# A change to a kernel

A Trainium2 kernel in raw Bass for eight cores. Each change is traced through the code before it is run; then its result is given, and at the end why.

## The inputs

From the reference program:

~~~python
D_MODEL = 4096
BATCH = 1
SEQ = 8192
DEPTH = 1
MIX_WIDTH = D_MODEL
D_A = MIX_WIDTH // 2
D_B = MIX_WIDTH - D_A
HEAD_DIM_A = 128
N_HEADS_A = D_A // HEAD_DIM_A
CHUNK = 128
CONV_W = 3
N_CONV_GROUPS = 16
IN_COLS = 2 * D_A + 3 * D_B
D_FF = ((8 * D_MODEL // 3 + 255) // 256) * 256
EPS = 1e-6
kernel_name = "hybrid_gmlp_shortconv_layer"
def setup_inputs(seed: int = 0) -> dict:
    key = jax.random.key(seed)
    ks = jax.random.split(key, 18)
    f32 = jnp.float32
    nrm = lambda k, shape, s: jax.random.normal(k, shape, f32) * s
    L = DEPTH
    return {
        "x": jax.random.normal(ks[0], (BATCH, SEQ, D_MODEL), f32),
        "mix_norm_g": 1.0 + nrm(ks[1], (L, D_MODEL), 0.02),
        "w_in": nrm(ks[2], (L, D_MODEL, IN_COLS), D_MODEL ** -0.5),
        "ln_v_g": 1.0 + nrm(ks[3], (L, D_A), 0.02),
        "ln_v_b": nrm(ks[4], (L, D_A), 0.02),
        "w_spatial": nrm(ks[5], (L, N_HEADS_A, CHUNK, CHUNK), 0.5 * CHUNK ** -0.5),
        "b_spatial": 1.0 + nrm(ks[6], (L, N_HEADS_A, CHUNK), 0.02),
        "conv_w": nrm(ks[7], (L, CONV_W, D_B), CONV_W ** -0.5),
        "out_norm_a_g": 1.0 + nrm(ks[8], (L, D_A), 0.02),
        "out_norm_b_g": 1.0 + nrm(ks[9], (L, D_B), 0.02),
        "w_out": nrm(ks[10], (L, MIX_WIDTH, D_MODEL), MIX_WIDTH ** -0.5),
        "ffn_norm_g": 1.0 + nrm(ks[11], (L, D_MODEL), 0.02),
        "w_gate": nrm(ks[12], (L, D_MODEL, D_FF), D_MODEL ** -0.5),
        "w_up": nrm(ks[13], (L, D_MODEL, D_FF), D_MODEL ** -0.5),
        "w_down": nrm(ks[14], (L, D_FF, D_MODEL), D_FF ** -0.5),
        "final_norm_g": 1.0 + nrm(ks[15], (D_MODEL,), 0.02),
    }
~~~

## The kernel

This version passes the check below. Parts that the changes do not touch are left out, as marked.

~~~python
import numpy as np
from contextlib import ExitStack
import concourse.bass as bass
import concourse.mybir as mybir
from concourse.bass_utils import run_bass_kernel_spmd
F32 = mybir.dt.float32
BF16 = mybir.dt.bfloat16
AF = mybir.ActivationFunctionType
ALU = mybir.AluOpType
AX = mybir.AxisListType
EPS = 1e-6
T = 1024
TH = 512
SMAX = 4
# ... lines 15 to 17 left out
BLK = 128 * 128
class Cfg:
    def __init__(self, D=4096, NHA=16, NCB=16, F=11008, NCORES=8, ksub=(4, 4, 4, 4)):
        self.D, self.NHA, self.NCB, self.F, self.NCORES = D, NHA, NCB, F, NCORES
        self.KT = D // 128
        self.KP = self.KT // 2
        self.FP = F // 256
        self.DA, self.DB = NHA * 128, NCB * 128
        self.QA, self.QB = NHA // 2, NCB // 2
        self.QIN = 2 * self.QA + 3 * self.QB
        self.QD = self.KT // 2
        self.ksub = ksub
        assert sum(ksub) == self.KP and self.QA + self.QB == self.KP
        o = 0
        self.c_gmix = o; o += self.KT
        self.c_gffn = o; o += self.KT
        self.c_gfin = o; o += self.KT
        self.c_lnvg = o; o += NHA
        self.c_lnvb = o; o += NHA
        self.c_gy = o; o += NHA + NCB
        self.c_cw = o; o += 3 * NCB
        self.NCOLS = o
class _Op:
    __slots__ = ("eng", "emit", "deps", "raw", "is_dma", "key", "done", "n_dma")
class Sched:
    ENGS = ("pe", "act", "dve", "pool", "sp")
    def __init__(self):
        self.ops = []
        self.lastw = {}
        self.readers = {}
        self.cnt = {e: 0 for e in self.ENGS}
        self.dcnt = {}
    def add(self, eng, emit, reads=(), writes=(), dma_key=None, n_dma=1):
        idx = len(self.ops)
        deps, raw = set(), set()
        for r in reads:
            if r in self.lastw:
                deps.add(self.lastw[r]); raw.add(self.lastw[r])
            if r[0] == "P":
                for rd in self.readers.get(r, ()):
                    if self.ops[rd].eng != eng:
                        deps.add(rd)
        for w in writes:
            if w in self.lastw:
                deps.add(self.lastw[w]); raw.add(self.lastw[w])
            deps.update(self.readers.get(w, ()))
        op = _Op()
        op.eng, op.emit, op.is_dma, op.key, op.n_dma = eng, emit, dma_key is not None, dma_key, n_dma
        keep = set()
        for d in deps:
            dop = self.ops[d]
            if dop.is_dma:
                keep.add(d)
            elif dop.eng == eng and not op.is_dma:
                if eng != "pe":
                    keep.add(d)
            else:
                keep.add(d)
        op.deps = keep
        if op.is_dma:
            self.dcnt[dma_key] = self.dcnt.get(dma_key, 0) + n_dma
            op.done = ("d:" + dma_key, 16 * self.dcnt[dma_key])
        else:
            self.cnt[eng] += 1
            op.done = ("e:" + eng, self.cnt[eng])
        for r in reads:
            self.readers.setdefault(r, []).append(idx)
        for w in writes:
            self.lastw[w] = idx
            self.readers[w] = []
        self.ops.append(op)
        return idx
# ... lines 90 to 93 left out
    def emit(self, eng_name, eng, sems):
        known = {}
        for op in self.ops:
# ... lines 97 to 103 left out
            for s, v in waits.items():
                if known.get(s, 0) >= v:
                    continue
                eng.wait_ge(sems[s], v)
                known[s] = v
            res = op.emit(eng)
            if op.is_dma:
                assert len(res) == op.n_dma
                for ins in res:
                    ins.then_inc(sems[op.done[0]], 16)
            else:
                res.then_inc(sems[op.done[0]], 1)
PORDER = (1, 5, 4, 2, 3, 6, 7)
# ... lines 117 to 125 stand in the diff
        return 7 * len(self.subs)
def window_starts(cfg):
    n = 3 * cfg.QD
    return [cfg.FP * i // n for i in range(n + cfg.QD + 1)]
# ... lines 130 to 132 left out
def build_program(cfg):
    c = cfg
    D, KT, KP, FP, NHA, NCB = c.D, c.KT, c.KP, c.FP, c.NHA, c.NCB
    nc = bass.Bass("TRN2", target_bir_lowering=False)
    x_d = nc.dram_tensor("xt", [D, T], F32, kind="ExternalInput").ap()
# ... lines 138 to 142 left out
    win_d = nc.dram_tensor("w_in", [c.QIN, KP * 4 * BLK], F32, kind="ExternalInput").ap()
    wout_d = nc.dram_tensor("w_out", [c.QD, KP * 4 * BLK], F32, kind="ExternalInput").ap()
    wg_d = nc.dram_tensor("w_gate", [FP, KP * 4 * BLK], F32, kind="ExternalInput").ap()
    wu_d = nc.dram_tensor("w_up", [FP, KP * 4 * BLK], F32, kind="ExternalInput").ap()
# ... lines 147 to 149 left out
    x2_d = nc.dram_tensor("x2_s", [D, T], F32, kind="Internal").ap()
    h_d = nc.dram_tensor("h_s", [KP, 128, 7 * TH], BF16, kind="Internal").ap()
    a_d = nc.dram_tensor("a_s", [FP, 128, 7 * TH], BF16, kind="Internal").ap()
    def pair_view(t_d, i):
        return t_d[i * 256:(i + 1) * 256, :].rearrange("(k p) t -> p k t", p=128)
    es = ExitStack()
    with es:
# ... lines 157 to 160 left out
        WV = sb("WV", [128, NVAR, 7 * SMAX * 128], BF16)
        CB0 = sb("CB0", [128, 2, T], F32)
        CB1 = sb("CB1", [128, 2, T], F32)
        MX = sb("MX", [128, 2, T + 2], F32)
        Z = sb("Z", [128, 3, T], F32)
        SS = sb("SS", [128, 2, T], F32)
        RR = sb("RR", [128, T], F32)[:]
        COLS = sb("COLS", [128, c.NCOLS], F32)
        IDF = sb("IDF", [128, 128], F32)
        ONESF = sb("ONESF", [128, 128], F32)
        EPSC = sb("EPSC", [128, 1], F32)
        ST = sb("ST", [128, 2, 16], F32)
        SX = sb("SX", [128, 40], F32)
        HVF = sb("HV", [128, max(128, 8 * KP)], BF16)
        CH = sb("CH", [128, 4], F32)
        PS = es.enter_context(nc.psum_tensor("PS", [128, 8, 512], F32))
        HV = HVF[:, 0:8 * KP].rearrange("p (a b c) -> p a b c", b=4, c=2)
        ONESB = HVF[:, 0:128]
        CBF = [CB0, CB1]
        MXF = MX[:].rearrange("p a b -> p (a b)")
        PB0 = MXF[:, 0:2 * T].rearrange("p (k t) -> p k t", t=T)
        MR = ["M0", "M1", "M2", "M3"]
# ... lines 183 to 185 left out
        CBS = Zf[:, 1024:1024 + NHA * 128].rearrange("p (h t) -> p h t", t=128)
        RA, RB, R2 = Z[:, 0, :], Z[:, 1, :], Z[:, 2, :]
        RAR, RBR, R2R, RRR = ["Z0", "Z1"], ["Z2", "Z3"], ["Z4", "Z5"], ["R0", "R1"]
        SACC = SS[:, 0, :]
        SSR = ["S0", "S1", "SQ0", "SQ1"]
        xb = AP[:].bitcast(F32)
        def slot(s):
            return AP[:, s * 7 * TH:(s + 1) * 7 * TH].rearrange("p (v t) -> p v t", t=TH)
        def slot_res(s, v):
            return "A%d" % (7 * s + v)
        def kbuf(o):
            return (xb[:, o * 256:o * 256 + 2 * T].rearrange("p (k t) -> p k t", t=T),
# ... lines 198 to 203 stand in the diff
        def blocks(r):
            f = len(r) // 4
            return [list(r[f * i:f * (i + 1)]) for i in range(4)]
        sch = Sched()
        units = []
        def weight_tiles(n):
            q, k = units[n]
            s = q.subs[k]
            off = (q.pair0 + sum(q.subs[:k])) * 4 * BLK
            return s, q.src[q.qi, off:off + s * 4 * BLK].rearrange("(p f) -> p f", p=128)
        def emit_wdma(n):
            if n >= len(units):
                return
            s, src = weight_tiles(n)
# ... lines 218 to 228 left out
        def emit_prep(n):
# ... lines 230 to 233 left out
            U = WV[:, v, :].rearrange("p (b f) -> p b f", f=SMAX * 128)[:, :, 0:w]
# ... lines 235 to 244 left out
        def emit_xform(src, src_res, dst, dst_res, pool=()):
            S = src.rearrange("p k (m t) -> p k m t", t=TH)
            S4 = src.rearrange("p k (m t) -> p (k m) t", t=TH)
            sr = blocks(src_res)
            src_res = list(src_res)
            two = {0: (0, 1, ALU.add), 1: (2, 3, ALU.add), 2: (0, 2, ALU.subtract), 3: (1, 3, ALU.subtract),
                   4: (0, 3, ALU.add)}
            def one(eng, v):
                a, b, op = two[v]
                sch.add(eng, lambda e: e.tensor_tensor(out=dst[:, v, :], in0=S4[:, a, :], in1=S4[:, b, :], op=op),
                        reads=sr[a] + sr[b], writes=[dst_res(v)])
            for v in pool:
                one("pool", v)
            if 4 not in pool:
                one("dve", 4)
            sch.add("act", lambda e: e.copy(out=dst[:, 5:7, :], in_=S4[:, 0:4:3, :]),
                    reads=src_res, writes=[dst_res(5), dst_res(6)])
            sch.add("dve", lambda e: e.tensor_tensor(out=dst[:, 2:4, :], in0=S[:, 0], in1=S[:, 1], op=ALU.subtract),
                    reads=src_res, writes=[dst_res(2), dst_res(3)])
            if 0 not in pool and 1 not in pool:
                sch.add("dve", lambda e: e.tensor_tensor(out=dst[:, 0:2, :], in0=S[:, :, 0, :], in1=S[:, :, 1, :],
                                                         op=ALU.add),
                        reads=src_res, writes=[dst_res(0), dst_res(1)])
            else:
                for v in (0, 1):
                    if v not in pool:
                        one("dve", v)
# ... lines 272 to 274 left out
        def emit_pe(n):
# ... lines 276 to 279 left out
            U = WV[:, v, :].rearrange("p (b f) -> p b f", f=SMAX * 128)[:, :, 0:w]
            p0 = sum(q.subs[:k])
            sl = [q.slots[p0 + i] for i in range(s)]
            first, last = k == 0, k == len(q.subs) - 1
            def group(p, idx):
                b = p - 1
                def f(e):
                    r = None
                    for i in idx:
                        r = e.matmul(out=bank(b), lhsT=U[:, WSEL[p], i * 128:(i + 1) * 128],
                                     rhs=slot(sl[i])[:, XSEL[p], :],
                                     start=(first and i == 0), stop=(last and i == s - 1))
                    return r
                sch.add("pe", f, reads=["U%d.%d" % (v, WSEL[p])] + [slot_res(sl[i], XSEL[p]) for i in idx],
                        writes=["P%d" % b])
            if q.entry is not None:
                for i in range(s):
                    if n < len(units[0][0].subs) and i == s // 2:
                        prep_to(n + 1 if not last else n + 2)
# ... lines 299 to 308 stand in the diff
                def h(e):
# ... lines 310 to 338 stand in the diff
                r = "%s.%d" % (rname, 2 * n + m)
                sch.add("pool", lambda e, v=v, m=m: e.tensor_tensor(out=v, in0=v, in1=R[:, m * TH:(m + 1) * TH],
                                                                    op=ALU.mult),
                        reads=[r, rres[m]], writes=[r])
# ... lines 343 to 373 stand in the diff
                    out=src[:, k, :], in0=src[:, k, :], scalar=col(gcol + k), in1=R, op0=ALU.mult, op1=ALU.mult),
                    reads=sres[k * len(sres) // 2:(k + 1) * len(sres) // 2] + ["COLS"] + rres,
                    writes=sres[k * len(sres) // 2:(k + 1) * len(sres) // 2])
        quads = []
        tail = []
        def add_quad(q):
            quads.append(q)
            return q
        def place():
            for i, q in enumerate(quads):
                for idx, fn in post_tasks.get(i, ()):
# ... lines 385 to 396 left out
        def later(idx, fn):
            post_tasks.setdefault(len(quads) - 1, []).append((idx, fn))
# ... lines 399 to 477 left out
        def tok_finish():
            RT = SX[:, NTK:NTK + 8]
            sch.add("dve", lambda e: e.tensor_reduce(out=RT, in_=SX[:, 0:NTK].rearrange("p (b q) -> p b q", q=4),
                                                     axis=AX.X, op=ALU.add), reads=["SX"], writes=["RT"])
# ... lines 482 to 502 left out
        def halo_rest():
# ... lines 504 to 508 left out
            sch.add("act", lambda e: e.activation(out=HR, in_=bank(7)[:, 0:2], func=AF.Sqrt, bias=EPSC[:, 0:1],
                                                  scale=1.0 / D),
                    reads=["P7", "EPSC"] + HM, writes=HM)
            sch.add("dve", lambda e: e.reciprocal(out=HR, in_=HR), reads=HM, writes=HM)
            sch.add("dve", lambda e: e.tensor_tensor(
                out=XS, in0=XH, in1=col(c.c_gmix, KT).unsqueeze(2).broadcast_to([128, KT, 2]), op=ALU.mult),
                reads=HM + ["COLS"], writes=HM)
            sch.add("dve", lambda e: e.tensor_tensor(
                out=XS, in0=XS, in1=HR.unsqueeze(1).broadcast_to([128, KT, 2]), op=ALU.mult), reads=HM, writes=HM)
            XSP = XS.rearrange("p (i k) j -> p i k j", k=2)
            sch.add("dve", lambda e: e.tensor_copy(out=HV[:, :, 0, :], in_=XSP[:, :, 1, :]), reads=HM, writes=["HV"])
            sch.add("dve", lambda e: e.tensor_tensor(out=HV[:, :, 1, :], in0=XSP[:, :, 0, :], in1=XSP[:, :, 1, :],
                                                     op=ALU.subtract), reads=HM, writes=["HV"])
# ... lines 522 to 528 stand in the diff
            if i == 0:
                for t in range(3):
                    tok_load(t)
            g = c.c_gmix + 2 * i
            sch.add("act", lambda e: e.mul(out=v[:, 0, :], in_=v[:, 0, :], mul=col(g)),
                    reads=r[0:len(r) // 2] + ["COLS"], writes=r[0:len(r) // 2])
            sch.add("pool", lambda e: e.tensor_scalar(out=v[:, 1, :], in0=v[:, 1, :], scalar1=col(g + 1), scalar2=None,
                                                      op0=ALU.mult),
                    reads=r[len(r) // 2:] + ["COLS"], writes=r[len(r) // 2:])
            q = len(r) // 4
            S = v.rearrange("p k (m t) -> p k m t", t=TH)
            S4 = v.rearrange("p k (m t) -> p (k m) t", t=TH)
            dst = slot(i)
# ... lines 542 to 564 left out
        S2T, RST = ST[:, 0, :], ST[:, 1, :]
        GVT = MXF[:, 0:16 * 128].rearrange("p (b d) -> p b d", d=128)
        VLN = CB0[:].rearrange("p a b -> p (a b)")[:, 0:1024].bitcast(BF16).rearrange("p (b d) -> p b d", d=128)
        def v_turn(r):
            n, m = r // 2, r % 2
            def f(e):
                o = None
                for b in range(4):
                    o = e.matmul(out=bank(7)[:, b * 128:(b + 1) * 128],
                                 lhsT=CB0[:, n, m * TH + b * 128:m * TH + (b + 1) * 128], rhs=IDF[:],
                                 start=True, stop=True)
                return o
            sch.add("pe", f, reads=["C0.%d" % r, "IDF"], writes=["P7"])
# ... lines 578 to 591 stand in the diff
            sch.add("dve", lambda e: e.reciprocal(out=RST, in_=RST), reads=["st3"], writes=["st3"])
        def v_scale(r):
# ... lines 594 to 613 stand in the diff
                    reads=cres("C1"), writes=["Y%d" % pair], dma_key="sy")
        def mul_c1(src, res, n):
            r = ["C1.%d" % (2 * n), "C1.%d" % (2 * n + 1)]
            sch.add("dve", lambda e: e.tensor_tensor(out=CB1[:, n, :], in0=CB1[:, n, :], in1=src[:, n, :], op=ALU.mult),
# ... lines 618 to 654 stand in the diff
            cb = 2 * j + n
            w = lambda kk: col(c.c_cw + kk * NCB + cb)
            t1 = CB0[:, n, :]
            tr = ["C0.%d" % (2 * n), "C0.%d" % (2 * n + 1)]
            for kk in (1, 2):
                sch.add("dve", lambda e, kk=kk: e.scalar_tensor_tensor(
                    out=t1, in0=MX[:, n, kk:T + kk], scalar=w(kk), in1=t1, op0=ALU.mult, op1=ALU.add),
                    reads=MR + ["COLS"] + tr, writes=tr)
        def conv0(j, n):
            cb = 2 * j + n
            tr = ["C0.%d" % (2 * n), "C0.%d" % (2 * n + 1)]
            sch.add("act", lambda e: e.mul(out=CB0[:, n, :], in_=MX[:, n, 0:T], mul=col(c.c_cw + cb)),
                    reads=MR + ["COLS"], writes=tr)
        def r_square():
# ... lines 669 to 679 stand in the diff
            later(6, lambda j=j: conv(j, 0))
# ... lines 681 to 695 stand in the diff
        ysrc[KP - 1] = (CB1[:], cres("C1"))
        if KP == 16:
            ysrc[13], ysrc[14] = (PB0, MR), (CB0[:], cres("C0"))
        def load_y(i):
            v, r = ysrc[i]
            sch.add("sp", lambda e: [e.dma_start(out=v, in_=pair_view(y_d, i))], reads=["Y%d" % i], writes=r,
                    dma_key="x%d" % i)
        def free_after(q):
            res, busy, p = [], set(q.slots), 0
            for s in q.subs:
# ... lines 706 to 711 left out
        fr = free_after(qb_last)
        todo = list(range(min(KP - 1, 13)))
        for k in range(len(qb_last.subs)):
            now = [i for i in todo if set(range(8 * (i + 1) // 7, (8 * (i + 1) + 7) // 7 + 1)) <= fr[k] or k == len(fr) - 1]
            todo = [i for i in todo if i not in now]
            if KP == 16 and k == 2:
                now.append(13)
            qb_last.after[k] = [lambda i=i: load_y(i) for i in now]
        def entry_y(i):
            v, r = ysrc[i]
            if i == 2 and KP == 16:
                load_y(14)
            if i == c.QA:
# ... lines 725 to 742 stand in the diff
        VO = Zf[:, 0:7 * TH // 2].bitcast(BF16)
        VO3 = VO.rearrange("p (v t) -> p v t", t=TH)
        vo_res = lambda v: "Z%d" % (v // 2)
        def gain(dst, dres, b, j, n):
            sch.add("act", lambda e: e.mul(out=dst[:, n, :], in_=CBF[b][:, n, :], mul=col(c.c_gffn + 2 * j + n)),
                    reads=["C%d.%d" % (b, 2 * n), "C%d.%d" % (b, 2 * n + 1), "COLS"], writes=dres[2 * n:2 * n + 2])
        def store_h(j):
            sch.add("pool", lambda e: [e.dma_start(out=h_d[j], in_=VO)], reads=ZR[0:4], writes=["H%d" % j], dma_key="sh")
        def load_h(i):
            sch.add("sp", lambda e: [e.dma_start(out=AP[:, i * 7 * TH:(i + 1) * 7 * TH], in_=h_d[i])],
# ... lines 753 to 779 stand in the diff
                    now = [i for i in todo if i in fr[k]]
                    todo = [i for i in todo if i not in now]
                    q.after[k] = [lambda i=i: load_h(i) for i in now]
        AV = MXF[:, 0:7 * TH // 2].bitcast(BF16)
        AV3 = AV.rearrange("p (v t) -> p v t", t=TH)
        def a_mul():
            for n in range(2):
                r = ["C1.%d" % (2 * n), "C1.%d" % (2 * n + 1)]
                sch.add("dve", lambda e, n=n: e.tensor_tensor(out=CB1[:, n, :], in0=CB1[:, n, :], in1=CB0[:, n, :],
                                                              op=ALU.mult),
                        reads=r + cres("C0")[2 * n:2 * n + 2], writes=r)
        def store_a(j):
            sch.add("pool", lambda e: [e.dma_start(out=a_d[j], in_=AV)], reads=["AV%d" % v for v in range(7)],
                    writes=["D%d" % j], dma_key="sa")
        def m_claim(a, b):
# ... lines 795 to 810 stand in the diff
        W = window_starts(c)
        def load_a(pos):
            s = pos % RING
            sch.add("sp", lambda e: [e.dma_start(out=AP[:, s * 7 * TH:(s + 1) * 7 * TH], in_=a_d[pos % FP])],
                    reads=["D%d" % (pos % FP)], writes=[slot_res(s, v) for v in range(7)], dma_key="v%d" % s)
        q = quads[-1]
        fr = free_after(q)
        npos = min(RING, FP)
        todo = list(range(npos))
        late = []
        for k in range(len(q.subs)):
            now = [i for i in todo if i in fr[k] or k == len(fr) - 1]
            todo = [i for i in todo if i not in now]
            q.after[k] = [lambda i=i: load_a(i) for i in now if i != FP - 1]
            late += [i for i in now if i == FP - 1]
        for i in late:
            later(9, lambda i=i: load_a(i))
        nd = 3 * c.QD
        loaded = npos
        for n in range(nd):
# ... lines 831 to 845 stand in the diff
                while loaded < need:
                    new.append(loaded)
                    loaded += 1
                assert loaded >= min(hi, W[nd - 1 + c.QD])
# ... lines 850 to 858 stand in the diff
            fsrc[i] = kbuf(8 * i)
        def load_f(i):
            v, r = fsrc[i]
            sch.add("sp", lambda e: [e.dma_start(out=v, in_=pair_view(x2_d, i))], reads=["X%d" % i], writes=r,
                    dma_key="x%d" % i)
        fr = free_after(q)
        todo = list(range(KP - 2))
        forder = [KP - 2]
        for k in range(len(q.subs)):
            now = [i for i in todo if set(range(8 * i // 7, (8 * i + 7) // 7 + 1)) <= fr[k] or k == len(fr) - 1]
            todo = [i for i in todo if i not in now]
# ... lines 870 to 873 left out
        for q in quads:
            for k in range(len(q.subs)):
                units.append((q, k))
        emit_setup()
        prep_to(0)
        nfirst = len(quads[0].subs)
        for n in range(len(units)):
            q, k = units[n]
            if n >= nfirst:
                prep_to(n + 2)
            emit_pe(n)
            for f in q.after.get(k, ()):
# ... lines 886 to 906 stand in the diff
        for n in sch.sem_names():
            sems[n] = es.enter_context(nc.semaphore(n.replace(":", "_")))
        with nc.allow_low_precision("bf16 matmul operands, fp32 PSUM accumulation"):
# ... lines 910 to 928 left out
def pack_down(w, cfg):
    W = window_starts(cfg)
    rows = []
    for j in range(cfg.QD):
        subs = [s for p in range(3) for s in window_subs(W[(p + 1) * cfg.QD + j] - W[p * cfg.QD + j])]
# ... lines 934 to 936 left out
    return np.ascontiguousarray(np.concatenate(rows, axis=0))
# ... lines 938 to 945 left out
    return np.ascontiguousarray(np.concatenate(parts, axis=1), dtype=np.float32)
# ... lines 947 to 972 left out
        halo = np.zeros((2, c.D), np.float32)
# ... lines 974 to 982 left out
def kernel(x, mix_norm_g, w_in, ln_v_g, ln_v_b, w_spatial, b_spatial, conv_w,
# ... lines 984 to 986 left out
    B, S, D = x.shape
# ... lines 988 to 1002 left out
    res = run_bass_kernel_spmd(nc, in_maps, core_ids=list(range(cfg.NCORES)))
    out = np.concatenate([np.asarray(r["out"]).T for r in res.results], axis=0)
    return np.ascontiguousarray(out).reshape(B, S, D).astype(np.float32)
~~~

## The check

Each version is built for the chip and then run in the instruction-level simulator with its race detector on. The run must end, and the outputs must be finite and agree with the reference within bounds. A version can fail by a data race, a semaphore race, a deadlock, NaN or inf, wrong values, a read of memory that it has not written, or a refusal by the build. The simulator fills memory that was never written with NaN and refuses most reads of bytes that still belong to an earlier tile.

## Change 1, to the kernel above

~~~diff
--- before.py
+++ after.py
@@ -117,9 +117,9 @@
 WSEL = {5: 0, 2: 1, 6: 2, 7: 3, 1: 4, 3: 5, 4: 6}
 XSEL = {6: 0, 7: 1, 4: 2, 3: 3, 1: 4, 2: 5, 5: 6}
 class Quad:
-    def __init__(self, src, qi, subs, slots, post, halo=None, entry=None, pair0=0):
+    def __init__(self, src, qi, subs, slots, steps, post=None, halo=None, entry=None, pair0=0):
         self.src, self.qi, self.subs, self.slots = src, qi, subs, slots
-        self.post, self.halo, self.entry, self.pair0 = post, halo, entry, pair0
+        self.steps, self.post, self.halo, self.entry, self.pair0 = steps, post, halo, entry, pair0
         self.tasks = []
         self.after = {}
     def groups(self):
@@ -198,6 +198,7 @@
                     ["A%d" % (o + j) for j in range(8)])
         def bank(b):
             return PS[:, b, :]
+        HALO = bank(7)[:, 508:512]
         col = lambda a, n=1: COLS[:, a:a + n]
         def cres(rname):
             return ["%s.%d" % (rname, i) for i in range(4)]
@@ -299,10 +300,14 @@
                     q.entry(p0 + i)
                     for p in PORDER:
                         group(p, [i])
+                        if last and i == s - 1:
+                            q.steps[p]()
                     run_tasks(q, 7 * k + 7 * (i + 1) / s)
             else:
                 for g, p in enumerate(PORDER):
                     group(p, range(s))
+                    if last:
+                        q.steps[p]()
                     run_tasks(q, 7 * k + g + 1)
             if q.halo is not None:
                 hb = ((5, 0, 0), (3, 1, 0), (2, 2, 2), (4, 3, 2))
@@ -310,29 +315,36 @@
                     r = None
                     for i in range(s):
                         for m, (p, hv, o) in enumerate(hb):
-                            r = e.matmul(out=bank(7)[:, o:o + 2], lhsT=U[:, WSEL[p], i * 128:(i + 1) * 128],
+                            r = e.matmul(out=HALO[:, o:o + 2], lhsT=U[:, WSEL[p], i * 128:(i + 1) * 128],
                                          rhs=HV[:, p0 + i, hv, :],
                                          start=(first and i == 0 and m == 0), stop=False, skip_group_check=True)
                     return r
-                sch.add("pe", h, reads=["U%d.%d" % (v, WSEL[p]) for p in (2, 3, 4, 5)] + ["HV"], writes=["P7"])
+                sch.add("pe", h, reads=["U%d.%d" % (v, WSEL[p]) for p in (2, 3, 4, 5)] + ["HV"],
+                        writes=["P7h", "P7"] if first else ["P7h"])
         BORD = ((1, 0), (0, 1), (1, 1), (0, 0))
-        def emit_combine(dst, rname):
+        def combine_steps(dst, rname):
             C = lambda n, m: dst[:, n, m * TH:(m + 1) * TH]
             R = lambda n, m: "%s.%d" % (rname, 2 * n + m)
-            for p, n, m in ((1, 1, 1), (5, 0, 1), (4, 1, 0)):
-                sch.add("act", lambda e, p=p, n=n, m=m: e.copy(out=C(n, m), in_=bank(p - 1)),
-                        reads=["P%d" % (p - 1)], writes=[R(n, m)])
+            def cp(p, n, m):
+                sch.add("act", lambda e: e.copy(out=C(n, m), in_=bank(p - 1)), reads=["P%d" % (p - 1)], writes=[R(n, m)])
             def tt(n, m, a, ar, b, br, op):
                 sch.add("dve", lambda e: e.tensor_tensor(out=C(n, m), in0=a, in1=b, op=op),
                         reads=[ar, br], writes=[R(n, m)])
-            tt(0, 0, C(1, 1), R(1, 1), C(0, 1), R(0, 1), ALU.subtract)
-            tt(0, 0, C(0, 0), R(0, 0), C(1, 0), R(1, 0), ALU.subtract)
-            tt(1, 0, bank(1), "P1", C(1, 0), R(1, 0), ALU.subtract)
-            tt(1, 1, C(1, 1), R(1, 1), bank(1), "P1", ALU.subtract)
-            tt(0, 1, bank(2), "P2", C(0, 1), R(0, 1), ALU.add)
-            tt(1, 1, bank(2), "P2", C(1, 1), R(1, 1), ALU.add)
-            tt(1, 1, bank(5), "P5", C(1, 1), R(1, 1), ALU.add)
-            tt(0, 0, bank(6), "P6", C(0, 0), R(0, 0), ALU.add)
+            def s5():
+                cp(5, 0, 1)
+                tt(0, 0, C(1, 1), R(1, 1), C(0, 1), R(0, 1), ALU.subtract)
+            def s4():
+                cp(4, 1, 0)
+                tt(0, 0, C(0, 0), R(0, 0), C(1, 0), R(1, 0), ALU.subtract)
+            def s2():
+                tt(1, 0, bank(1), "P1", C(1, 0), R(1, 0), ALU.subtract)
+                tt(1, 1, C(1, 1), R(1, 1), bank(1), "P1", ALU.subtract)
+            def s3():
+                tt(0, 1, bank(2), "P2", C(0, 1), R(0, 1), ALU.add)
+                tt(1, 1, bank(2), "P2", C(1, 1), R(1, 1), ALU.add)
+            return {1: lambda: cp(1, 1, 1), 5: s5, 4: s4, 2: s2, 3: s3,
+                    6: lambda: tt(1, 1, bank(5), "P5", C(1, 1), R(1, 1), ALU.add),
+                    7: lambda: tt(0, 0, bank(6), "P6", C(0, 0), R(0, 0), ALU.add)}
         def pool_mul(dst, rname, R, rres, blocks=BORD):
             for n, m in blocks:
                 v = dst[:, n, m * TH:(m + 1) * TH]
@@ -343,31 +355,33 @@
         def act_fn(dst, rname, n, func):
             r = ["%s.%d" % (rname, 2 * n), "%s.%d" % (rname, 2 * n + 1)]
             sch.add("act", lambda e: e.activation(out=dst[:, n, :], in_=dst[:, n, :], func=func), reads=r, writes=r)
-        acc = {"first": [True, True], "ring": 0}
-        def emit_square(src, res, n, m, eng="pool"):
-            k = acc["ring"]
-            acc["ring"] = 1 - k
-            sq = SS[:, 1, k * TH:(k + 1) * TH]
-            sch.add("act", lambda e: e.activation(out=sq, in_=src[:, n, m * TH:(m + 1) * TH], func=AF.Square),
-                    reads=[res[2 * n + m]], writes=["SQ%d" % k])
-            a = SACC[:, m * TH:(m + 1) * TH]
-            if acc["first"][m]:
-                sch.add(eng, lambda e: e.tensor_copy(out=a, in_=sq), reads=["SQ%d" % k], writes=["S%d" % m])
-                acc["first"][m] = False
+        acc = {"first": True}
+        SQ = SS[:, 1, :]
+        def emit_square(src, res, n, dve=False):
+            rd = list(res[2 * n:2 * n + 2])
+            if acc["first"]:
+                sch.add("act", lambda e: e.activation(out=SACC, in_=src[:, n, :], func=AF.Square),
+                        reads=rd, writes=["S0", "S1"])
+                acc["first"] = False
+                return
+            sch.add("act", lambda e: e.activation(out=SQ, in_=src[:, n, :], func=AF.Square), reads=rd, writes=["SQ0", "SQ1"])
+            if dve:
+                sch.add("dve", lambda e: e.tensor_tensor(out=SACC, in0=SACC, in1=SQ, op=ALU.add),
+                        reads=["SQ0", "SQ1", "S0", "S1"], writes=["S0", "S1"])
             else:
-                sch.add(eng, lambda e: e.tensor_tensor(out=a, in0=a, in1=sq, op=ALU.add),
-                        reads=["SQ%d" % k, "S%d" % m], writes=["S%d" % m])
+                sch.add("pool", lambda e: [e.dma_start(out=SACC, in_=SQ, accum_op=ALU.add)],
+                        reads=["SQ0", "SQ1", "S0", "S1"], writes=["S0", "S1"], dma_key="qa")
         def emit_rms(dst, dres, scale):
             for m in range(2):
                 sl = slice(m * TH, (m + 1) * TH)
                 sch.add("pe", lambda e, sl=sl: e.matmul(out=bank(7), lhsT=ONESF[:], rhs=SACC[:, sl], start=True, stop=True),
-                        reads=["S%d" % m, "ONESF"], writes=["P7"])
+                        reads=["S%d" % m, "ONESF"], writes=["P7", "P7h"])
                 sch.add("act", lambda e, sl=sl: e.activation(out=dst[:, sl], in_=bank(7), func=AF.Sqrt,
                                                              bias=EPSC[:, 0:1], scale=scale),
                         reads=["P7", "EPSC"], writes=[dres[m]])
                 sch.add("dve", lambda e, sl=sl: e.reciprocal(out=dst[:, sl], in_=dst[:, sl]),
                         reads=[dres[m]], writes=[dres[m]])
-            acc["first"] = [True, True]
+            acc["first"] = True
         def emit_norm(src, sres, gcol, R, rres):
             for k in range(2):
                 sch.add("dve", lambda e, k=k: e.scalar_tensor_tensor(
@@ -522,7 +536,6 @@
             sch.add("dve", lambda e: e.tensor_copy(out=HV[:, :, 2, :], in_=XSP[:, :, 0, :]), reads=HM, writes=["HV"])
             sch.add("dve", lambda e: e.tensor_tensor(out=HV[:, :, 3, :], in0=XSP[:, :, 1, :], in1=XSP[:, :, 0, :],
                                                      op=ALU.subtract), reads=HM, writes=["HV"])
-            acc["ring"] = 0
         TPP = -(-NTK // KP)
         def entry_mix(i):
             v, r = xsrc[i]
@@ -578,14 +591,10 @@
             sch.add("act", lambda e: e.copy(out=GVT[:, 4 * r:4 * r + 4, :],
                                             in_=bank(7).rearrange("p (b d) -> p b d", d=128)),
                     reads=["P7"], writes=["M%d" % r])
-            k = acc["ring"]
-            acc["ring"] = 1 - k
-            sq = SS[:, 1, k * TH:(k + 1) * TH]
-            sch.add("act", lambda e: e.activation(out=sq, in_=GVT[:, 4 * r:4 * r + 4, :].rearrange("p b d -> p (b d)"),
-                                                  func=AF.Square), reads=["M%d" % r], writes=["SQ%d" % k])
-            sch.add("dve", lambda e: e.tensor_reduce(out=S2T[:, 4 * r:4 * r + 4],
-                                                     in_=sq.rearrange("p (b d) -> p b d", d=128),
-                                                     axis=AX.X, op=ALU.add), reads=["SQ%d" % k], writes=["st2"])
+            for b in range(4):
+                sch.add("act", lambda e, b=b: e.activation(
+                    out=CB0[:, n, m * TH + b * 128:m * TH + (b + 1) * 128], in_=GVT[:, 4 * r + b, :], func=AF.Square,
+                    accum_out=S2T[:, 4 * r + b:4 * r + b + 1]), reads=["M%d" % r], writes=["C0.%d" % r, "st2"])
         def v_norm():
             sch.add("act", lambda e: e.activation(out=RST, in_=S2T, func=AF.Sqrt, bias=EPSC[:, 0:1], scale=1.0 / 128),
                     reads=["st2", "EPSC"], writes=["st3"])
@@ -594,20 +603,21 @@
             for b in range(4 * r, 4 * r + 4):
                 sch.add("act", lambda e, b=b: e.mul(out=VLN[:, b, :], in_=GVT[:, b, :], mul=RST[:, b:b + 1]),
                         reads=["M%d" % r, "st3"], writes=["C0.%d" % (r // 2)])
-        def v_mix(j, r):
-            n, m = r // 2, r % 2
+        def v_mix(j, b0, nb):
+            n, r = b0 // 8, b0 // 4
             h = 2 * j + n
             def f(e):
                 o = None
-                for b in range(4):
-                    o = e.matmul(out=bank(7)[:, b * 128:(b + 1) * 128], lhsT=VLN[:, 4 * r + b, :],
+                for b in range(nb):
+                    o = e.matmul(out=bank(7)[:, b * 128:(b + 1) * 128], lhsT=VLN[:, b0 + b, :],
                                  rhs=WST[:, h, :], start=True, stop=True)
                 return o
             sch.add("pe", f, reads=["C0.%d" % n, "Z0", "Z1"], writes=["P7"])
-            o3 = PB0[:, n, m * TH:(m + 1) * TH].rearrange("p (b t) -> p b t", t=128)
+            t0 = (b0 % 8) * 128
+            o3 = PB0[:, n, t0:t0 + nb * 128].rearrange("p (b t) -> p b t", t=128)
             sch.add("dve", lambda e: e.scalar_tensor_tensor(
-                out=o3, in0=bank(7).rearrange("p (b t) -> p b t", t=128), scalar=col(c.c_lnvg + h),
-                in1=CBS[:, h, :].unsqueeze(1).broadcast_to([128, 4, 128]), op0=ALU.mult, op1=ALU.add),
+                out=o3, in0=bank(7)[:, 0:nb * 128].rearrange("p (b t) -> p b t", t=128), scalar=col(c.c_lnvg + h),
+                in1=CBS[:, h, :].unsqueeze(1).broadcast_to([128, nb, 128]), op0=ALU.mult, op1=ALU.add),
                 reads=["P7", "COLS"] + ZR[2:], writes=["M%d" % r])
         def store_y(pair):
             sch.add("pool", lambda e: [e.dma_start(out=pair_view(y_d, pair), in_=CB1[:])],
@@ -618,37 +628,37 @@
                     reads=r + res[2 * n:2 * n + 2], writes=r)
         kslots = list(range(KP))
         for j in range(c.QA):
-            add_quad(Quad(win_d, c.QA + j, c.ksub, kslots, lambda: emit_combine(CB0, "C0"),
+            add_quad(Quad(win_d, c.QA + j, c.ksub, kslots, combine_steps(CB0, "C0"),
                           entry=entry_mix if j == 0 else None))
             later(0, lambda: pool_mul(CB0, "C0", RR, RRR))
             later(6, lambda: act_fn(CB0, "C0", 1, AF.Gelu_apprx_tanh))
             later(8, lambda: act_fn(CB0, "C0", 0, AF.Gelu_apprx_tanh))
-            for idx, r in ((9, 2), (11, 3), (13, 0), (15, 1)):
+            for idx, r in ((11, 2), (13, 3), (15, 0), (17, 1)):
                 later(idx, lambda r=r: v_turn(r))
-            later(18, v_norm)
-            for idx, r in ((19, 0), (20, 1), (21, 2), (22, 3)):
-                later(idx, lambda r=r: v_scale(r))
-            for idx, r in ((23, 0), (25, 1), (28, 2), (30, 3)):
-                later(idx, lambda j=j, r=r: v_mix(j, r))
-            add_quad(Quad(win_d, j, c.ksub, kslots, lambda: emit_combine(CB1, "C1")))
+            later(19, v_norm)
+            for r in range(4):
+                later(29 + r, lambda r=r: v_scale(r))
+            nb = 4 if j < c.QA - 1 else 2
+            for t, idx in enumerate((40, 41, 47, 48) if nb == 4 else (40, 40.5, 41, 41.5, 46, 46.5, 47, 47.5)):
+                later(idx, lambda j=j, t=t, nb=nb: v_mix(j, t * nb, nb))
+            add_quad(Quad(win_d, j, c.ksub, kslots, combine_steps(CB1, "C1")))
             later(0, lambda: pool_mul(CB1, "C1", RR, RRR))
-            later(6, lambda: act_fn(CB1, "C1", 1, AF.Gelu_apprx_tanh))
-            later(8, lambda: act_fn(CB1, "C1", 0, AF.Gelu_apprx_tanh))
-            later(9, lambda: mul_c1(PB0, MR, 1))
-            later(11, lambda: mul_c1(PB0, MR, 0))
-            later(13, lambda j=j: store_y(j))
-            for idx, nm in ((14, (1, 0)), (16, (1, 1)), (18, (0, 0)), (20, (0, 1))):
-                later(idx, lambda nm=nm: emit_square(CB1[:], cres("C1"), *nm))
+            later(7, lambda: act_fn(CB1, "C1", 1, AF.Gelu_apprx_tanh))
+            later(9, lambda: act_fn(CB1, "C1", 0, AF.Gelu_apprx_tanh))
+            later(29, lambda: mul_c1(PB0, MR, 1))
+            later(31, lambda: mul_c1(PB0, MR, 0))
+            later(33, lambda j=j: store_y(j))
+            later(34, lambda: emit_square(CB1[:], cres("C1"), 1))
+            later(38, lambda: emit_square(CB1[:], cres("C1"), 0))
             if j == 0:
                 later(21, halo_load)
                 later(26, halo_rest)
         def post_c():
-            emit_combine(CB0, "C0")
-            sch.add("act", lambda e: e.copy(out=CH[:], in_=bank(7)[:, 0:4]), reads=["P7"], writes=["CH"])
+            sch.add("act", lambda e: e.copy(out=CH[:], in_=HALO), reads=["P7h"], writes=["CH"])
         def z_mul():
-            sch.add("dve", lambda e: e.tensor_tensor(out=MX[:, :, 0:2], in0=bank(7)[:, 0:4].rearrange("p (n j) -> p n j", j=2),
+            sch.add("dve", lambda e: e.tensor_tensor(out=MX[:, :, 0:2], in0=HALO.rearrange("p (n j) -> p n j", j=2),
                                                      in1=CH[:].rearrange("p (n j) -> p n j", j=2), op=ALU.mult),
-                    reads=["P7", "CH"], writes=MR)
+                    reads=["P7h", "CH"], writes=MR)
             sch.add("dve", lambda e: e.tensor_tensor(out=MX[:, :, 2:T + 2], in0=CB1[:], in1=CB0[:], op=ALU.mult),
                     reads=cres("C1") + cres("C0"), writes=MR)
         def conv(j, n):
@@ -669,11 +679,11 @@
             sch.add("dve", lambda e: e.tensor_tensor(out=R2, in0=RR[:], in1=RR[:], op=ALU.mult),
                     reads=RRR, writes=R2R)
         for j in range(c.QB):
-            add_quad(Quad(win_d, 2 * c.QA + c.QB + j, c.ksub, kslots, post_c, halo=True))
+            add_quad(Quad(win_d, 2 * c.QA + c.QB + j, c.ksub, kslots, combine_steps(CB0, "C0"), post_c, halo=True))
             if j == 0:
                 later(0, r_square)
             later(0, lambda: pool_mul(CB0, "C0", R2, R2R))
-            add_quad(Quad(win_d, 2 * c.QA + 2 * c.QB + j, c.ksub, kslots, lambda: emit_combine(CB1, "C1"), halo=True))
+            add_quad(Quad(win_d, 2 * c.QA + 2 * c.QB + j, c.ksub, kslots, combine_steps(CB1, "C1"), halo=True))
             later(1, z_mul)
             later(4, lambda j=j: conv0(j, 0))
             later(5, lambda j=j: conv0(j, 1))
@@ -681,15 +691,15 @@
             later(9, lambda j=j: conv(j, 1))
             later(11, lambda: pool_mul(CB0, "C0", RR, RRR, ((0, 0), (0, 1), (1, 0), (1, 1))))
             if j == 0:
-                later(10, lambda: emit_rms(RA, RAR, 1.0 / c.DA))
-            add_quad(Quad(win_d, 2 * c.QA + j, c.ksub, kslots, lambda: emit_combine(CB1, "C1")))
+                later(24, lambda: emit_rms(RA, RAR, 1.0 / c.DA))
+            add_quad(Quad(win_d, 2 * c.QA + j, c.ksub, kslots, combine_steps(CB1, "C1")))
             lastb = j == c.QB - 1
             later(0, lambda: mul_c1(CB0, cres("C0"), 1))
             later(0 if lastb else 2, lambda: mul_c1(CB0, cres("C0"), 0))
             if not lastb:
                 later(4, lambda j=j: store_y(c.QA + j))
-            for idx, nm in ((6, (1, 0)), (9, (1, 1)), (12, (0, 0)), (15, (0, 1))):
-                later(idx / 6 if lastb else idx, lambda nm=nm: emit_square(CB1[:], cres("C1"), *nm))
+            later(1 if lastb else 6, lambda: emit_square(CB1[:], cres("C1"), 1))
+            later(2 if lastb else 10, lambda: emit_square(CB1[:], cres("C1"), 0))
         ysrc = {}
         for i in range(min(KP - 1, 13)):
             ysrc[i] = kbuf(8 * (i + 1))
@@ -725,18 +735,13 @@
                 emit_rms(RB, RBR, 1.0 / c.DB)
             R, rres = (RA, RAR) if i < c.QA else (RB, RBR)
             emit_norm(v, r, c.c_gy + 2 * i, R, rres)
-            emit_xform(v, r, slot(i), lambda vv: slot_res(i, vv), pool=(4, 1))
-        def res_load(j, src_d, sname):
-            sch.add("pool", lambda e: [e.dma_start(out=PB0, in_=pair_view(src_d, j))],
-                    reads=["%s%d" % (sname, j)], writes=MR, dma_key="rl")
-        def res_add(b, eng):
-            CBx = CBF[b]
-            for n, m in BORD:
-                r = "C%d.%d" % (b, 2 * n + m)
-                v = CBx[:, n, m * TH:(m + 1) * TH]
-                w = PB0[:, n, m * TH:(m + 1) * TH]
-                sch.add(eng, lambda e, v=v, w=w: e.tensor_tensor(out=v, in0=v, in1=w, op=ALU.add),
-                        reads=[r, "M%d" % (2 * n + m)], writes=[r])
+            emit_xform(v, r, slot(i), lambda vv: slot_res(i, vv))
+        def res_acc(j, b, src_d, sname):
+            sch.add("pool", lambda e: [e.dma_start(out=CBF[b][:], in_=pair_view(src_d, j), accum_op=ALU.add)],
+                    reads=["%s%d" % (sname, j)] + cres("C%d" % b), writes=cres("C%d" % b), dma_key="rl%d" % b)
+        def acc_x2(j, b):
+            sch.add("pool", lambda e: [e.dma_start(out=pair_view(x2_d, j), in_=CBF[b][:], accum_op=ALU.add)],
+                    reads=cres("C%d" % b) + ["X%d" % j], writes=["X%d" % j], dma_key="sx%d" % b)
         def store_x2(j, b):
             sch.add("pool", lambda e: [e.dma_start(out=pair_view(x2_d, j), in_=CBF[b][:])],
                     reads=cres("C%d" % b), writes=["X%d" % j], dma_key="sx%d" % b)
@@ -753,27 +758,25 @@
                     reads=["H%d" % i], writes=[slot_res(i, v) for v in range(7)], dma_key="v%d" % i)
         for j in range(c.QD):
             b = j % 2
-            q = add_quad(Quad(wout_d, j, c.ksub, kslots, lambda b=b: emit_combine(CBF[b], "C%d" % b),
+            q = add_quad(Quad(wout_d, j, c.ksub, kslots, combine_steps(CBF[b], "C%d" % b),
                               entry=entry_y if j == 0 else None))
-            q.tasks.append((26 if j == 0 else 10, lambda j=j: res_load(j, x_d, "XIN")))
+            later(0, lambda b=b, j=j: res_acc(j, b, x_d, "XIN"))
             if j < c.QD - 1:
-                later(1, lambda b=b: res_add(b, "pool"))
                 later(8, lambda j=j, b=b: store_x2(j, b))
-                for idx, nm in ((9, (1, 0)), (11, (0, 1)), (13, (1, 1)), (15, (0, 0))):
-                    later(idx, lambda b=b, nm=nm: emit_square(CBF[b][:], cres("C%d" % b), *nm))
+                later(9, lambda b=b: emit_square(CBF[b][:], cres("C%d" % b), 1))
+                later(14, lambda b=b: emit_square(CBF[b][:], cres("C%d" % b), 0))
                 for n in range(2):
                     later(19 + 2 * n, lambda b=b, j=j, n=n: gain(CBF[b][:], cres("C%d" % b), b, j, n))
-                later(22, lambda b=b: emit_xform(CBF[b][:], cres("C%d" % b), VO3, vo_res, pool=(4,)))
+                later(22, lambda b=b: emit_xform(CBF[b][:], cres("C%d" % b), VO3, vo_res))
                 later(26, lambda j=j: store_h(j))
             else:
-                later(0, lambda b=b: res_add(b, "dve"))
-                later(0, lambda b=b, j=j: gain(PB0, MR, b, j, 0))
-                later(0, lambda b=b, j=j: gain(PB0, MR, b, j, 1))
-                later(2, lambda j=j, b=b: store_x2(j, b))
-                later(3, lambda: emit_xform(PB0, MR, slot(KP - 1), lambda vv: slot_res(KP - 1, vv), pool=(4,)))
-                for idx, nm in ((7, (1, 0)), (8, (0, 1)), (9, (1, 1)), (10, (0, 0))):
-                    later(idx, lambda b=b, nm=nm: emit_square(CBF[b][:], cres("C%d" % b), *nm))
-                later(14, lambda: emit_rms(RR, RRR, 1.0 / D))
+                later(8, lambda b=b, j=j: gain(PB0, MR, b, j, 0))
+                later(8, lambda b=b, j=j: gain(PB0, MR, b, j, 1))
+                later(10, lambda: emit_xform(PB0, MR, slot(KP - 1), lambda vv: slot_res(KP - 1, vv)))
+                later(10, lambda j=j, b=b: store_x2(j, b))
+                later(11, lambda b=b: emit_square(CBF[b][:], cres("C%d" % b), 1))
+                later(15, lambda b=b: emit_square(CBF[b][:], cres("C%d" % b), 0))
+                later(25, lambda: emit_rms(RR, RRR, 1.0 / D))
                 fr = free_after(q)
                 todo = list(range(KP - 1))
                 for k in range(len(q.subs)):
@@ -795,16 +798,16 @@
             sch.add("dve", lambda e: e.memset(MXF[:, 0:1], 0.0), reads=a, writes=a + b)
         AVR = ["AV%d" % v for v in range(7)]
         for j in range(FP):
-            add_quad(Quad(wg_d, j, c.ksub, kslots, lambda: emit_combine(CB0, "C0")))
+            add_quad(Quad(wg_d, j, c.ksub, kslots, combine_steps(CB0, "C0")))
             later(0, lambda: pool_mul(CB0, "C0", RR, RRR))
             later(6, lambda: act_fn(CB0, "C0", 1, AF.Silu))
             later(8, lambda: act_fn(CB0, "C0", 0, AF.Silu))
             later(10, lambda: pool_mul(CB0, "C0", RR, RRR))
             if j == 0:
                 later(20, lambda: m_claim(MR, AVR))
-            add_quad(Quad(wu_d, j, c.ksub, kslots, lambda: emit_combine(CB1, "C1")))
+            add_quad(Quad(wu_d, j, c.ksub, kslots, combine_steps(CB1, "C1")))
             later(1, a_mul)
-            later(4, lambda: emit_xform(CB1[:], cres("C1"), AV3, lambda v: "AV%d" % v, pool=(4, 1)))
+            later(4, lambda: emit_xform(CB1[:], cres("C1"), AV3, lambda v: "AV%d" % v))
             later(8, lambda j=j: store_a(j))
             if j == FP - 1:
                 later(9, lambda: m_claim(AVR, MR))
@@ -831,15 +834,16 @@
             j, b, lastp = n % c.QD, n % 2, n >= 2 * c.QD
             win = list(range(W[n], W[n + c.QD]))
             q = add_quad(Quad(wd_d, j, window_subs(len(win)), [p % RING for p in win],
-                              lambda b=b: emit_combine(CBF[b], "C%d" % b), pair0=W[n] - W[j]))
-            q.tasks.append((10, lambda j=j: res_load(j, x2_d, "X")))
+                              combine_steps(CBF[b], "C%d" % b), pair0=W[n] - W[j]))
             if n < nd - 1:
-                later(1, lambda b=b: res_add(b, "pool"))
-                if n != nd - 2:
-                    later(8, lambda j=j, b=b: store_x2(j, b))
                 if lastp:
-                    for idx, nm in ((9, (1, 0)), (11, (0, 1)), (13, (1, 1)), (15, (0, 0))):
-                        later(idx, lambda b=b, nm=nm: emit_square(CBF[b][:], cres("C%d" % b), *nm))
+                    later(0, lambda b=b, j=j: res_acc(j, b, x2_d, "X"))
+                    if n != nd - 2:
+                        later(8, lambda j=j, b=b: store_x2(j, b))
+                    later(9, lambda b=b: emit_square(CBF[b][:], cres("C%d" % b), 1))
+                    later(14, lambda b=b: emit_square(CBF[b][:], cres("C%d" % b), 0))
+                else:
+                    later(0, lambda b=b, j=j: acc_x2(j, b))
                 hi = W[n + 1 + c.QD]
                 need = min(W[n + 1] + RING, W[nd - 1 + c.QD])
                 new = []
@@ -850,9 +854,16 @@
                 if new:
                     q.after[0] = [lambda i=i: load_a(i) for i in new]
             else:
-                later(0, lambda b=b: res_add(b, "dve"))
-                for nm in BORD:
-                    later(1, lambda b=b, nm=nm: emit_square(CBF[b][:], cres("C%d" % b), *nm, eng="dve"))
+                q.tasks.append((6, lambda j=j: sch.add(
+                    "pool", lambda e: [e.dma_start(out=PB0, in_=pair_view(x2_d, j))],
+                    reads=["X%d" % j], writes=MR, dma_key="rl")))
+                for nn in (1, 0):
+                    later(0, lambda b=b, nn=nn: sch.add(
+                        "dve", lambda e: e.tensor_tensor(out=CBF[b][:, nn, :], in0=CBF[b][:, nn, :], in1=PB0[:, nn, :],
+                                                         op=ALU.add),
+                        reads=cres("C%d" % b)[2 * nn:2 * nn + 2] + MR[2 * nn:2 * nn + 2],
+                        writes=cres("C%d" % b)[2 * nn:2 * nn + 2]))
+                    later(1, lambda b=b, nn=nn: emit_square(CBF[b][:], cres("C%d" % b), nn, dve=True))
         fsrc = {KP - 1: (CBF[(nd - 1) % 2][:], cres("C%d" % ((nd - 1) % 2))),
                 KP - 2: (CBF[nd % 2][:], cres("C%d" % (nd % 2)))}
         for i in range(KP - 2):
@@ -886,21 +897,14 @@
                 f()
             if k == len(q.subs) - 1:
                 run_tasks(q, 1000)
-                q.post()
+                if q.post is not None:
+                    q.post()
         while tail:
             tail.pop(0)[1]()
         emit_rms(RR, RRR, 1.0 / D)
         for t, i in enumerate(forder):
             v, r = fsrc[i]
-            if t % 3 == 1:
-                for k in range(2):
-                    h = r[k * len(r) // 2:(k + 1) * len(r) // 2]
-                    sch.add("act", lambda e, v=v, k=k, i=i: e.mul(out=v[:, k, :], in_=v[:, k, :], mul=col(c.c_gfin + 2 * i + k)),
-                            reads=h + ["COLS"], writes=h)
-                    sch.add("pool", lambda e, v=v, k=k: e.tensor_tensor(out=v[:, k, :], in0=v[:, k, :], in1=RR, op=ALU.mult),
-                            reads=h + RRR, writes=h)
-            else:
-                emit_norm(v, r, c.c_gfin + 2 * i, RR, RRR)
+            emit_norm(v, r, c.c_gfin + 2 * i, RR, RRR)
             sch.add("sp", lambda e, i=i, v=v: [e.dma_start(out=pair_view(out_d, i), in_=v)],
                     reads=r, dma_key="o%d" % (t % 3))
         sems = {}
~~~

### Trace

1. The diff, hunk by hunk.
- `Quad` gains `steps`; `post` becomes optional.
- `HALO = bank(7)[:, 508:512]`: the halo accumulator moves from columns 0:4 to 508:512 of PSUM bank 7.
- `emit_pe` calls `q.steps[p]()` after each group of the last sub-unit.
- Halo matmuls write `["P7h", "P7"]` in the first unit, `["P7h"]` afterwards. `combine_steps` reads banks 0 to 6.
- `emit_square` covers a whole row and accumulates into SACC by a Pool DMA, key "qa". `emit_rms` writes "P7", "P7h".
- `acc["ring"] = 0` is removed.
- `v_turn` squares with `accum_out` into S2T, with CB0 as scratch.
- `v_mix(j, b0, nb)` uses `nb*128` columns of bank 7.
- Task indices move; `post_c` and `z_mul` read "P7h".
- B loop: the RA `emit_rms` moves from index 10 to 24.
- `res_acc` and `acc_x2` are accumulating Pool DMAs, keys "rl0/1" and "sx0/1".
- The out and down loops are rewired to these.

2. Task placement. `later` files a task under the quad just added, and the body of `place` is left out. The printed lines fix the origin: `later(0, pool_mul(CB0...))` needs the combined CB0, so index 0 lies at the start of the next quad. A quad has `7 * len(self.subs)` = 28 groups. An index of 28 or more therefore falls a quad further on, as `v_mix` at 28 and 30 did in the old code.

3. Last trip of the A loop, j = 7. Call the v quad V7, the u quad U7 and the next quad B0. B0 is `Quad(win_d, 2*QA+QB+0, ..., halo=True)`.
- `v_turn` at 11 to 17 and `v_norm` at 19 fall in U7.
- `v_scale` at 29 to 32 falls in B0 at groups 1 to 4.
- `nb = 2`, and indices 40 to 41.5 fall in B0 at 12 to 13.5, inside unit k=1 (groups 8 to 14).
- Indices 46 to 47.5 fall at 18 to 19.5, inside unit k=2.

The old indices put `v_mix` in B0 only at groups 0 and 2, before any halo matmul. Now all eight calls lie between the halo matmuls of k=0 and k=3. The choice of `nb = 2` keeps columns 0:256 clear of 508:512, which fits this placement.

4. PE order in B0. The halo block follows the groups of each unit, so the order is: h(k=0), four `v_mix`, h(k=1), four `v_mix`, h(k=2), h(k=3). Only h(k=0) has `start=(first and i == 0 and m == 0)` true. Every `v_mix` matmul has `start=True`, and it writes bank 7 on 128 partitions.

5. Do disjoint columns protect the open halo group? The Trainium skill, "PSUM — Partial Sum Buffer", states that a `first_mm` matmul clears the written-bits of the whole 2 KiB bank on the quadrants it writes. A later matmul without the flag overwrites where the bit is clear.
- After h(k=0), columns 508:512 hold the sum over pairs 0 to 3, with bits set.
- `v_mix` at group 12 clears all bits of bank 7.
- h(k=1) at i=0 overwrites 508:510 (m=0) and 510:512 (m=2). Pairs 0 to 3 are lost.
- `v_mix` at 18 clears the bits again, and h(k=2) overwrites. Pairs 4 to 7 are lost.

`post_c` then copies a sum over pairs 8 to 15 only. MX[:, :, 0:2] for j=0 is wrong, and so are the first two tokens of 256 conv channels. That is a wrong-value fault, limited in extent. On a core whose halo is all zeros the loss is zero.

6. Is the DVE read of bank 7 in `v_mix` ordered against the halo matmuls? The scalar_tensor_tensor has `reads=["P7", "COLS"] + ZR[2:]` and reads columns 0:256. The next PE writer of bank 7 is h(k=1), with `writes=["P7h"]`.
- In `Sched.add` a write depends on `lastw[w]` and `readers[w]` of that name alone.
- `lastw["P7h"]` is h(k=0), a PE op, dropped by `if eng != "pe"`.
- `readers["P7h"]` is empty, since the first reader is `post_c`.

So h(k=1) carries no dependency through bank 7 on the DVE read queued at 13.5.

7. Is there an indirect wait? h(k=1) also reads U variants and "HV".
- "HV" was written long before.
- The U variants of unit n were prepared by `prep_to(n + 2)` two units earlier, so those ops precede the `v_mix` read in program order. A wait on them says nothing about later DVE work.
- The group p=7 between index 13.5 and h reads the same U and old slots. It writes "P6", whose readers belong to U7's combine.

After the last `v_mix` matmul of k=1, PE runs at most one group of four matmuls and then 16 halo matmuls into bank 7, while DVE is free to be reading it. The same page warns that two engines on one bank and quadrant collide even at disjoint columns. Both cover all 128 partitions. This is an unordered PE write against a DVE read of bank 7, repeated at h(k=2) against the read from 19.5.

8. The opposite direction. `v_mix`'s matmul writes "P7" and waits for earlier "P7" readers, so consecutive `v_mix` calls are ordered. The DVE read at 12 waits on its own matmul, which follows h(k=0) in PE completion order. That side closes.

9. `emit_rms(RA)` at `later(24)` is filed under the second halo quad and so runs in the third quad, which has no halo. It writes "P7h" and waits for `z_mul`'s read. The last A square, `later(38)` of U7, falls in the second halo quad at 10, ahead of it. The first B square, `later(6)` of the third quad, comes after it, so `acc["first"]` resets between the two sums.

10. CH hand-over. `post_c` reads "P7h" on ACT after h(k=3). The next quad's first halo writes "P7h" and waits for that reader. `z_mul` at index 1 of the third quad reads "P7h" after the second quad's last halo. Ordered by name.

11. CB0 and CB1 lifetimes with the later indices.
- VLN lies in CB0 bytes 0:4096, names "C0.0" and "C0.1". It is read at groups 12 to 20 of the next CB0 quad, whose combine starts in k=3 at group 22. `R(0,1)` and `R(0,0)` wait for those readers.
- `mul_c1` at 29 and 31, the store at 33 and the squares at 34 and 38 land in groups 1 to 10 of the next CB1 quad, before its combine.
- The four squares in `v_turn` overwrite the CB0 block named "C0.r" after the PE read of that name.

12. `combine_steps` follows PORDER 1, 5, 4, 2, 3, 6, 7. Each step reads "P(p-1)" right after its group, and the arithmetic order equals the old list. Each `tensor_tensor` has at most one PSUM input.

13. Accumulating DMAs. All are issued from Pool, fp32 on both sides.
- "qa": each DMA reads and writes "S0", "S1", so each waits for the previous one; one is in flight at a time.
- "rl0/1" and "sx0/1" each touch one CB buffer. The next combine into it waits for the earlier store, so counts of 16 per key stay unambiguous.
- In the first two down passes `acc_x2` adds into X j, written by `store_x2` in the out phase.

14. Weighing. Two faults sit in B0, both from `v_mix` running inside the open halo group. The cleared written-bits of step 5 give wrong values on every schedule, but only in two tokens per core, and they show only at the final comparison. The unordered pair of steps 6 and 7 follows from the dependency names and arises in the 17th quad, during the run. Its bytes are disjoint, so it counts only as a bank conflict; if that went unflagged, wrong values would be next. The forecast is a PSUM bank race on bank 7 between the halo matmuls and the `v_mix` read.

Verdict before the run: it fails with a data race (chance of passing: 10 in 100).

### Result

The version failed with a data race.

~~~text
PsumBankConflict: PSUM bank conflict (core 0): DVE READ(PS) and the earlier PE WRITE(PS) both use PSUM bank 7, partitions 0-31, and nothing orders them: the earlier instruction is PE instruction #2163 and engine DVE is only synchronized with PE instructions through #2147.
Prior Instruction I-2547 :  PE Matmult out=[dt.float32@PS_set+4094:[[4096, 128], [1, 2]]] in=[dt.bfloat16@HV_set+62:[[128, 128], [1, 2]], dt.bfloat16@WV_set+10624:[[10752, 128], [1, 128]]] start_tensor_calc=False stop_tensor_calc=False tile_size=(128, 128) tile_position=(0, 0)  update:S[e_pe]++1
Current Instruction I-32436 : DVE TensorScalarPtr out=[dt.float32@MX_set+768:[[2052, 128], [1, 256]]] in=[dt.float32@PS_set+3584:[[4096, 128], [1, 256]], dt.float32@COLS_set+110:[[208, 128], [1, 1]], dt.float32@Z_set+2816:[[3072, 128], [0, 2], [1, 128]]] op0=AluOpType.mult reverse0=False op1=AluOpType.add reverse1=False apply_transpose=False is_tensor_scalar_addr=False is_scalar_tensor_tensor=True is_tensor_tensor_scan=False negate_second_output=False  update:S[e_dve]++1
~~~

## Trying a fix

Step 6 found it: PE #2163 is the last of the 16 matmuls of h(k=1), DVE is synchronized only through #2147, and the read is the v_mix at 41.5. Step 5's cleared bits need the same repair: all v_mix calls before h(k=0), whose "P7" write closes the pair.

~~~diff
--- before.py
+++ after.py
@@ -639,7 +639,6 @@
             for r in range(4):
                 later(29 + r, lambda r=r: v_scale(r))
-            nb = 4 if j < c.QA - 1 else 2
-            for t, idx in enumerate((40, 41, 47, 48) if nb == 4 else (40, 40.5, 41, 41.5, 46, 46.5, 47, 47.5)):
-                later(idx, lambda j=j, t=t, nb=nb: v_mix(j, t * nb, nb))
+            for t, idx in enumerate((40, 41, 47, 48) if j < c.QA - 1 else (33, 33.5, 34, 34.5)):
+                later(idx, lambda j=j, t=t: v_mix(j, 4 * t, 4))
             add_quad(Quad(win_d, j, c.ksub, kslots, combine_steps(CB1, "C1")))
             later(0, lambda: pool_mul(CB1, "C1", RR, RRR))
~~~

For j = 7 the calls fall at 5 to 6.5 of B0, after the last v_scale at 4 and before h(k=0). Its "P7" write waits for the last DVE read, and no start=True matmul then enters the open halo sum, so four blocks may fill all 512 columns. The risk is an untested later fault, such as the accumulating DMAs or accum_out, or a task rule in the left-out lines. The trace closes the named hand-overs, so a pass is likelier than not. Chance of passing: 77 in 100.

The patched version passed the check.

The pass confirms the new order for j = 7. It does not show whether the halo sum was wrong before; the patched version was not run on a chip. The patch cures both faults, and gives up the two-block calls and their spread over k=1 and k=2. It rests on the left-out `place` and `run_tasks`. Adding "P7" to each halo write would order the pair but leave the cleared bits of step 5.

## Why change 1 failed

The rule is in the Trainium skill, "PSUM — Partial Sum Buffer": two engines on one bank and quadrant collide even at disjoint columns, with an error status and wrong reads, so a chip gives wrong results too where the two overlap in time. Before the change `writes=["P7"]` covered each halo write, and the last `v_mix` calls ran before the first halo matmul.

The trace in hindsight. Steps 6 and 7 decided it and named the reported pair. Step 7 is false in "The group p=7 between index 13.5 and h": #2147 to #2163 leaves room for the 16 halo matmuls alone, so that group precedes the matmuls of the `v_mix` call at 41.5. The result settles that disjoint columns are flagged, and confirms the placement of the call at 41.5 in steps 2 and 3, which rested on the left-out body of `place` (the message does not show the calls at 46 to 47.5); step 7 also leaned on the left-out `prep_to`. The lost halo sum of step 5, and the guess of step 14 that "wrong values would be next", are neither shown nor refuted: the patched version moves those calls out of the open group.

To carry over. When a change gives part of a PSUM bank its own dependency name, or moves a task into an open accumulation group, check that every PE write to that bank is still ordered against every other engine's access to it on the same quadrant, and that no other group's `start=True` matmul lands in that bank and quadrant mid-group.
